# A change to a kernel

A Trainium2 kernel in Tile. Each change is traced through the code before it is run; then its result is given, and at the end why.

## The inputs

From the reference program:

~~~python
D_MODEL = 1024
BATCH = 1
SEQ = 1024
DEPTH = 1
GRID_W = 64
CTX_LEN = 256
D_MIX = D_MODEL
CONV_W = 4
CHUNK = 64
EPS = 1e-6
DA = D_MIX // 4
NH_A = 4
DH_A = DA // NH_A
DB = D_MIX // 2
HEAD_B = 64
NH_B = DB // HEAD_B
NG_B = 2
HPG_B = NH_B // NG_B
D_STATE = 64
DC = D_MIX - DA - DB
NB_C = 4
BW_C = DC // NB_C
RG_C = 8.0
D_FF = 4 * D_MODEL
SPLITS = (DA, DA, DA, DA, 2 * NH_A, 2 * NH_A, DB, DB, NG_B * D_STATE, NG_B * D_STATE, 2 * NH_B, DC, DC)
P_IN = sum(SPLITS)
kernel_name = "hybrid_mlstm_ssd_rglru_prefix_dit_block"
_first_inputs = setup_inputs
_narrow_inputs = setup_inputs
~~~

The reference program's inputs, by name, type and shape:

~~~text
x: float32 [1, 1024, 1024]
c: float32 [1, 1024]
ctx: float32 [1, 256, 1024]
c_ctx: float32 [1024]
w_ada: float32 [1, 1024, 6144]
b_ada: float32 [1, 6144]
g_mix: float32 [1, 1024]
w_in: float32 [1, 1024, 2848]
conv_a_w: float32 [1, 4, 512]
conv_a_b: float32 [1, 512]
b_ig: float32 [1, 2, 4]
b_fg: float32 [1, 2, 4]
g_head_a: float32 [1, 4, 64]
conv_b_w: float32 [1, 4, 768]
conv_b_b: float32 [1, 768]
dt_bias: float32 [1, 2, 8]
a_log: float32 [1, 2, 8]
d_skip: float32 [1, 8]
g_norm_b: float32 [1, 512]
conv_c_w: float32 [1, 4, 256]
conv_c_b: float32 [1, 256]
w_rg: float32 [1, 2, 2, 4, 64, 64]
b_rg: float32 [1, 2, 2, 256]
lam: float32 [1, 2, 256]
w_out: float32 [1, 1024, 1024]
g_mlp: float32 [1, 1024]
w_mlp1: float32 [1, 1024, 4096]
b_mlp1: float32 [1, 4096]
w_mlp2: float32 [1, 4096, 1024]
b_mlp2: float32 [1, 1024]
g_final: float32 [1024]
~~~

## The kernel

This version passes the check below. Parts that the changes do not touch are left out, as marked.

~~~python
from contextlib import ExitStack, contextmanager
import concourse.bass as bass
import concourse.tile as tile
from concourse import mybir
from concourse.masks import make_identity
F32 = mybir.dt.float32
F32R = mybir.dt.float32r
AF = mybir.ActivationFunctionType
ALU = mybir.AluOpType
AX = mybir.AxisListType
PSUM = bass.MemoryType.PSUM
DRAM = bass.MemoryType.DRAM
P = 128
D = 1024
KT = 8
NL = 1024
NC = 256
CO = 1026
FEW = 1282
NEG = -1.0e30
EPS = 1e-6
TINY = 1.2e-38
C_Q, C_K, C_V, C_O = 0, 256, 512, 768
C_IG, C_FG, C_Z, C_XS, C_BS, C_CS = 1024, 1032, 1040, 1552, 2064, 2192
C_DT, C_XR, C_GR = 2320, 2336, 2592
def tok(c):
    return c * P if c < 8 else CO + (c - 8) * P
def body(nc, tc, a, out, dbg=None, stop=None):
    V, S, G, T, SY = nc.vector, nc.scalar, nc.gpsimd, nc.tensor, nc.sync
    dbg = dbg or {}
    est = ExitStack()
    def dump(name, ap):
        if name in dbg:
            SY.dma_start(out=dbg[name], in_=ap)
    def pool(name, bufs=1, side=None, space=None):
        kw = {}
        if side is not None:
            kw["side"] = side
        if space is not None:
            kw["space"] = space
        cm = tc.tile_pool(name=name, bufs=bufs, **kw)
        return cm
    def mm(o, l, r, start=True, stop=True):
        T.matmul(o, l, r, start=start, stop=stop)
    def rstd(w, ss, n, scale):
        v, r, t = w[:, n:2 * n], w[:, 2 * n:3 * n], w[:, 3 * n:4 * n]
        V.tensor_scalar(out=v, in0=ss, scalar1=scale, scalar2=EPS, op0=ALU.mult, op1=ALU.add)
        S.activation(out=t, in_=v, func=AF.Sqrt)
        V.reciprocal(out=r, in_=t)
        V.tensor_tensor(out=t, in0=r, in1=r, op=ALU.mult)
        V.tensor_tensor(out=t, in0=t, in1=v, op=ALU.mult)
        V.tensor_scalar(out=t, in0=t, scalar1=-0.5, scalar2=1.5, op0=ALU.mult, op1=ALU.add)
        V.tensor_tensor(out=r, in0=r, in1=t, op=ALU.mult)
        return r
    @contextmanager
    def low(n=100000):
        with tc.high_priority(offset=-n):
            yield
    x, ctx = a["x"], a["ctx"]
    w_in, w_ada = a["w_in"][0], a["w_ada"][0]
    cst = est.enter_context(pool("cst"))
    yx = est.enter_context(pool("yx"))
    psd = est.enter_context(pool("psd", space=PSUM))
    psx = psd.tile([P, 512], F32, name="psx")
    ident = cst.tile([P, P], F32, name="ident")
    make_identity(nc, ident)
    identR = cst.tile([P, P], F32R, name="identR")
    V.tensor_copy(out=identR, in_=ident)
    ones = cst.tile([P, P], F32, name="ones")
    G.memset(ones, 1.0)
    V1 = cst.tile([P, 102], F32, name="V1")
    V2 = cst.tile([P, 72], F32, name="V2")
    SCL = cst.tile([P, KT, 32], F32, name="SCL")
    G.memset(SCL, 0.0)
    MODC = cst.tile([P, 2, KT, 2], F32, name="MODC")
    MODL = cst.tile([P, 32], F32, name="MODL")
    ACCA = cst.tile([P, 512], F32, name="ACCA")
    GB = cst.tile([P, 1], F32, name="GB")
    ROWB = cst.tile([P, 24], F32, name="ROWB")
    XH = [yx.tile([P, KT, 512], F32R, tag="yx", bufs=5, name=f"xh{i}") for i in range(2)]
    XL = [yx.tile([P, KT, 512], F32R, tag="yx", bufs=5, name=f"xl{i}") for i in range(2)]
    XC = yx.tile([P, 2, KT, NC], F32R, tag="yx", bufs=5, name="xc")
    wst = est.enter_context(pool("wst"))
    gpx = ExitStack()
    gp = gpx.enter_context(pool("gp"))
    drp = est.enter_context(pool("drp", space=DRAM))
    with ExitStack() as st:
        sp = st.enter_context(pool("sp"))
        pst = st.enter_context(pool("pst", space=PSUM))
        VC = sp.tile([16, P], F32, name="VC")
        VR1 = sp.tile([P, P], F32, name="VR1")
        VR2 = sp.tile([P, P], F32, name="VR2")
        ROW = sp.tile([1, 24], F32, name="ROW")
        def rows(dst, r0, ap1d, n):
            S.dma_start(out=dst[r0:r0 + n, :], in_=ap1d.rearrange("(r q) -> r q", q=P))
        b_ada = a["b_ada"][0]
        rows(VC, 0, a["c"][0], 8)
        rows(VC, 8, a["c_ctx"], 8)
        rows(VR1, 0, a["g_mix"][0], 8)
        rows(VR1, 8, b_ada[0:2048], 16)
        S.dma_start(out=VR1[24:32, :], in_=a["conv_c_w"][0].rearrange("j (t q) -> (j t) q", q=P))
        rows(VR1, 32, a["conv_c_b"][0], 2)
        S.dma_start(out=VR1[34:42, :], in_=a["b_rg"][0].rearrange("d g (t q) -> (d g t) q", q=P))
        S.dma_start(out=VR1[42:46, :], in_=a["lam"][0].rearrange("d (t q) -> (d t) q", q=P))
        S.dma_start(out=VR1[46:62, :], in_=a["conv_a_w"][0].rearrange("j (t q) -> (j t) q", q=P))
        rows(VR1, 62, a["conv_a_b"][0], 4)
        S.dma_start(out=VR1[66:90, :], in_=a["conv_b_w"][0].rearrange("j (t q) -> (j t) q", q=P))
        rows(VR1, 90, a["conv_b_b"][0], 6)
        rows(VR1, 96, a["g_norm_b"][0], 4)
        rows(VR2, 0, b_ada[2048:6144], 32)
        rows(VR2, 32, a["g_mlp"][0], 8)
        rows(VR2, 40, a["b_mlp1"][0], 32)
        S.dma_start(out=ROW[:, 0:8], in_=a["d_skip"])
        S.dma_start(out=ROW[:, 8:24], in_=a["a_log"].rearrange("o d h -> o (d h)"))
        S.dma_start(out=VR1[100:102, :], in_=a["g_head_a"][0].rearrange("(j q) k -> j (q k)", q=2))
        G.memset(GB, 0.0)
        for d in range(2):
            for j, (nm, n) in enumerate((("b_ig", 4), ("b_fg", 4), ("dt_bias", 8))):
                S.dma_start(out=GB[d * 32 + 4 * j:d * 32 + 4 * j + n, 0:1], in_=a[nm][0, d].rearrange("(h o) -> h o", o=1))
        pv = pst.tile([P, P], F32, tag="t", bufs=4, name="pvc")
        T.transpose(pv[:, 0:16], VC, ident[0:16, 0:16])
        S.activation(out=SCL[:, :, 0:2], in_=pv[:, 0:16].rearrange("p (e k) -> p k e", e=2), func=AF.Silu)
        pv = pst.tile([P, P], F32, tag="t", bufs=4, name="pv")
        T.transpose(pv[:, 0:102], VR1[0:102, :], ident[0:102, 0:102])
        V.tensor_copy(out=V1, in_=pv[:, 0:102])
        pv = pst.tile([P, P], F32, tag="t", bufs=4, name="pv2")
        T.transpose(pv[:, 0:72], VR2[0:72, :], ident[0:72, 0:72])
        V.tensor_copy(out=V2, in_=pv[:, 0:72])
        pv = pst.tile([P, 512], F32, tag="t", bufs=4, name="pv3")
        mm(pv[:, 0:24], ones[0:1, :], ROW[0:1, :])
        V.tensor_copy(out=ROWB, in_=pv[:, 0:24])
        def xin(j):
            src = x[0, j * P:(j + 1) * P, :] if j < 8 else ctx[0, (j - 8) * P:(j - 7) * P, :]
            t = sp.tile([P, D], F32, tag="xin", bufs=5, name=f"xin{j}")
            SY.dma_start(out=t, in_=src)
            return t
        xt, dgs = {}, {}
        def norm(j):
            t = xt[j]
            sq = sp.tile([P, D], F32, tag="sq", bufs=1, name="sq")
            ss = sp.tile([P, 4], F32, tag="ss", bufs=4, name="ss")
            S.activation(out=sq, in_=t, func=AF.Square, accum_out=ss[:, 0:1])
            rs = rstd(ss, ss[:, 0:1], 1, 1.0 / D)
            dgs[j] = sp.tile([P, P], F32, tag="dg", bufs=5, name="dg")
            V.tensor_scalar(out=dgs[j], in0=ident, scalar1=rs, scalar2=None, op0=ALU.mult)
        groups = [list(range(0, 4)), list(range(8, 10)), list(range(4, 8))]
        def xpose(gi, k):
            pt = pst.tile([P, 512], F32, tag="t", bufs=4, name="pt")
            for i, j in enumerate(groups[gi]):
                mm(pt[:, i * P:(i + 1) * P], xt[j][:, k * P:(k + 1) * P], dgs[j])
            return pt[:, 0:len(groups[gi]) * P]
        def modulate(gi, k, src):
            e = 1 if gi == 1 else 0
            if gi == 1:
                h, l = XC[:, 0, k, :], XC[:, 1, k, :]
            else:
                h, l = XH[gi // 2][:, k, :], XL[gi // 2][:, k, :]
            xm = sp.tile([P, 512], F32, tag="xm", bufs=4, name="xm")[:, 0:len(groups[gi]) * P]
            sc, sh = MODC[:, 1, k, e:e + 1], MODC[:, 0, k, e:e + 1]
            S.activation(out=h, in_=src, func=AF.Identity, scale=sc, bias=sh)
            V.tensor_scalar(out=xm, in0=src, scalar1=sc, scalar2=sh, op0=ALU.mult, op1=ALU.add)
            (G if k % 2 else V).tensor_tensor(out=l, in0=xm, in1=h.bitcast(F32), op=ALU.subtract)
        def ada_half(hf):
            pa = pst.tile([P, 256], F32, tag="pa", bufs=1, name=f"pa{hf}")
            for k in range(KT):
                t = sp.tile([P, 2, 512], F32, tag="ada", bufs=8, name=f"ada{hf}_{k}")
                SY.dma_start(out=t, in_=w_ada[k * P:(k + 1) * P, 0:2048].rearrange("p (s u c) -> p s u c", s=2, u=2)[:, :, hf, :])
                for i in range(4):
                    T.matmul(pa[32 * i:32 * i + 32, :], SCL[:, k, :], t[:, i // 2, (i % 2) * 256:(i % 2) * 256 + 256], start=(k == 0), stop=(k == KT - 1),
                             tile_position=(0, 32 * i))
            ar = sp.tile([P, 256], F32, tag="ar", bufs=2, name=f"ar{hf}")
            V.tensor_copy(out=ar, in_=pa)
            pv = pst.tile([P, 2, P], F32, tag="t", bufs=4, name="pv4")
            for t in range(2):
                T.transpose(pv[:, t, :], ar[:, t * P:(t + 1) * P], ident)
            pvv = pv.rearrange("p t (s u m) -> p s u t m", s=2, u=2)
            c0 = 4 * hf
            for s_ in range(2):
                for e in range(2):
                    V.tensor_tensor(out=MODC[:, s_, c0:c0 + 4, e].rearrange("p (u t) -> p u t", u=2), in0=pvv[:, s_, :, :, e],
                                    in1=V1[:, 8 + 8 * s_ + c0:12 + 8 * s_ + c0].rearrange("p (u t) -> p u t", u=2), op=ALU.add)
            V.scalar_tensor_tensor(out=MODC[:, 1, c0:c0 + 4], in0=MODC[:, 1, c0:c0 + 4], scalar=1.0, in1=V1[:, c0:c0 + 4].unsqueeze(2).broadcast_to([P, 4, 2]),
                                   op0=ALU.add, op1=ALU.mult)
        for j in groups[0]:
            xt[j] = xin(j)
        for j in groups[0]:
            norm(j)
        XN = sp.tile([P, KT, 512], F32, name="XN")
        for k in range(KT):
            S.activation(out=XN[:, k, :], in_=xpose(0, k), func=AF.Copy)
        for hf in range(2):
            ada_half(hf)
            for k in range(4 * hf, 4 * hf + 4):
                modulate(0, k, XN[:, k, :])
        for gi in (2, 1):
            for j in groups[gi]:
                xt[j] = xin(j)
            for j in groups[gi]:
                norm(j)
            for k in range(KT):
                modulate(gi, k, xpose(gi, k))
        dump("V1", V1)
        dump("V2", V2)
        dump("ROWB", ROWB)
        dump("GB", GB[0:48, 0:1])
        dump("xh0", XH[0].bitcast(F32))
        dump("xl0", XL[0].bitcast(F32))
        dump("xc", XC.bitcast(F32))
    if stop == "start":
        est.close()
        return
    class Ring:
        def __init__(self, po, n, cols, name, dt=F32):
            self.t = [po.tile([P, cols], dt, name=f"{name}{i}") for i in range(n)]
            self.i = 0
        def get(self, shape):
            t = self.t[self.i % len(self.t)]
            self.i += 1
            n = 1
            for s_ in shape[1:]:
                n *= s_
            v = t[0:shape[0], 0:n]
            if len(shape) == 3:
                v = v.rearrange("p (a b) -> p a b", a=shape[1])
            elif len(shape) == 4:
                v = v.rearrange("p (a b c) -> p a b c", a=shape[1], b=shape[2])
            return v
    mix = ExitStack()
    kq = mix.enter_context(pool("kq"))
    qT = [kq.tile([P, NL], F32, name=f"qT{j}") for j in range(2)]
    KV = kq.tile([P, 4, 1286], F32, name="KV")
    kT = [KV[:, j, :] for j in range(2)]
    vT = [KV[:, 2 + j, :] for j in range(2)]
    SAt = [kq.tile([P, 1040], F32, name=f"SA{j}") for j in range(2)]
    pmx = ExitStack()
    psm = pmx.enter_context(pool("psm", space=PSUM))
    pT = Ring(psm, 2, 512, "pst")
    pA, pB, pL = (Ring(psm, 1, 512, n_) for n_ in ("psa", "psb", "psl"))
    pAB = (pA, pB)
    HCD = drp.tile([2, P, NL], F32, name="HCD")
    ZD = drp.tile([4, P, NL], F32, name="ZD")
    XSD = drp.tile([4, P, 1282], F32, name="XSD")
    def rhs_x(seg, hl, k):
        if seg == 2:
            return XC[:, hl, k, :]
        return (XH if hl == 0 else XL)[seg][:, k, :]
    def wsplit(name, loads, n, split):
        hs, ls = [], []
        for h in range(2):
            raw = wst.tile([P, 4, n], F32, tag="raw", bufs=2, name=f"wr_{name}{h}")
            for o, c0, w in loads:
                SY.dma_start(out=raw[:, :, o:o + w], in_=w_in[h * 512:(h + 1) * 512, c0:c0 + w].rearrange("(k p) n -> p k n", p=P))
            wh = wst.tile([P, 4, P], F32R, tag="wh", bufs=3, name=f"wh_{name}{h}")
            wl = wst.tile([P, 4, P], F32R, tag="wl", bufs=3, name=f"wl_{name}{h}")
# ... lines 255 to 269 left out
    def proj(name, col, segs, evac, gates=False):
# ... lines 271 to 278 left out
        for grp in ([(0,), (1, 2)] if len(segs) == 3 else [(0,), (1,)]):
            ps = {}
            for seg in grp:
                t = psx if seg == 2 else psd.tile([P, 512], F32, tag="d", bufs=2, name=f"pd_{name}{seg}")
# ... lines 283 to 294 left out
    SEG_L, SEG_A = (0, 1), (0, 1, 2)
    def pads(xp):
        V.memset(xp[:, 0:2], 0.0)
        V.memset(xp[:, 1026:1028], 0.0)
        V.memset(xp[:, 1284:1286], 0.0)
    def conv(xp, dest, n, cw, cb):
        V.tensor_scalar(out=dest[:, 0:n], in0=xp[:, 0:n], scalar1=V1[:, cw[0]:cw[0] + 1], scalar2=V1[:, cb:cb + 1], op0=ALU.mult, op1=ALU.add)
        for j in range(1, 4):
            V.scalar_tensor_tensor(out=dest[:, 0:n], in0=xp[:, j:j + n], scalar=V1[:, cw[j]:cw[j] + 1], in1=dest[:, 0:n], op0=ALU.mult, op1=ALU.add)
    def seg_cols(seg, pad=0):
        return (seg * 512 + pad, seg * 512 + 512 + pad) if seg < 2 else (CO + pad, CO + NC + pad)
    def plain_feature(name, col, segs, dest):
        def ev(seg, ps):
            c0, c1 = seg_cols(seg)
            S.activation(out=dest[:, c0:c1], in_=ps, func=AF.Copy)
        proj(name, col, segs, ev)
    def conv_feature(name, col, segs, cw, cb, xp, dest):
        full = len(segs) == 3
        def ev(seg, ps):
            c0, c1 = seg_cols(seg, 2)
            S.activation(out=xp[:, c0:c1], in_=ps, func=AF.Copy)
        proj(name, col, segs, ev)
        n = FEW if full else NL
        with tc.high_priority():
            conv(xp, dest, n, cw, cb)
            S.activation(out=dest[:, 0:n], in_=dest[:, 0:n], func=AF.Silu)
    IB = gp.tile([P, 8], F32, name="IB")
    V.tensor_reduce(out=IB[0:64], in_=ident[0:64, 0:64].rearrange("p (a h) -> p h a", h=8), axis=AX.X, op=ALU.add)
    IRB = gp.tile([P, 4], F32, name="IRB")
    V.tensor_reduce(out=IRB[0:64], in_=ident[0:64, 0:64].rearrange("p (a e) -> p e a", e=4), axis=AX.X, op=ALU.add)
    IRA = gp.tile([P, 4], F32, name="IRA")
    V.tensor_reduce(out=IRA[0:64], in_=IB[0:64].rearrange("p (j b) -> p j b", b=2), axis=AX.X, op=ALU.add)
    SEL = gp.tile([P, 8], F32, name="SEL")
    V.tensor_reduce(out=SEL[0:64, 0:2], in_=ident[0:64, 0:64].rearrange("p (a s r) -> p s a r", s=2, r=16), axis=AX.XY, op=ALU.add)
    V.tensor_reduce(out=SEL[0:64, 2:4], in_=IB[0:64].rearrange("p (g e) -> p g e", e=4), axis=AX.X, op=ALU.add)
    V.tensor_reduce(out=SEL[0:64, 4:6], in_=IB[0:64].rearrange("p (j b) -> p b j", b=2), axis=AX.X, op=ALU.add)
    SB_ = gp.tile([P, 2, 64], F32R, name="SELB")
    SA_ = gp.tile([P, 2, 2, 64], F32R, name="SELA")
    G.memset(SA_.bitcast(F32), 0.0)
    V.tensor_copy(out=SB_[0:64], in_=SEL[0:64, 2:4].unsqueeze(2).broadcast_to([64, 2, 64]))
    for d in range(2):
        r = slice(32 * d, 32 * d + 32)
        V.tensor_scalar(out=SA_[r, d], in0=SEL[r, 4:6].unsqueeze(2).broadcast_to([32, 2, 64]), scalar1=0.125, scalar2=None, op0=ALU.mult)
    DSK = gp.tile([P, 4], F32, name="DSK")
    for q in range(2):
        V.tensor_copy(out=DSK[64 * q:64 * q + 64], in_=ROWB[64 * q:64 * q + 64, 0:8].rearrange("p (j q) -> p q j", q=2)[:, q])
    MK = [gp.tile([P, P], F32R, name=f"MK{d}") for d in range(2)]
    wA = gp.tile([P, 2, 10, 4], F32, name="wA")
    enA = gp.tile([P, 2, 10, 4], F32, name="enA")
    decA = gp.tile([P, 2, 10, 2], F32, name="decA")
    wB = gp.tile([P, 2, 10, 8], F32, name="wB")
    decB = gp.tile([P, 2, 10, 4], F32, name="decB")
    TXA = gp.tile([P, 8, 64], F32R, name="TXA")
    TXB = gp.tile([P, 8, 64], F32R, name="TXB")
    TRA = gp.tile([P, 8, 64], F32R, name="TRA")
    TRB = gp.tile([P, 8, 64], F32R, name="TRB")
    for t in (TXA, TRA, TRB):
        G.memset(t.bitcast(F32), 0.0)
    nA = gp.tile([P, 16], F32, name="nA")
    CP = gp.tile([P, 24], F32, name="CP")
    SSA = gp.tile([P, 128], F32, name="SSA")
    PR = gp.tile([P, 2, 16], F32, name="PR")
    def gate_math(GR, tri, g1, g2, g3, g4, LR, MR):
        tt = V.tensor_tensor
        TF, TB = tri[:, 0:128], tri[:, 128:256]
        G.affine_select(out=TF, in_=ones, pattern=[[1, P]], base=0, channel_multiplier=-1, compare_op=ALU.is_ge, fill=0.0)
        G.affine_select(out=TB, in_=ones, pattern=[[-1, P]], base=0, channel_multiplier=1, compare_op=ALU.is_ge, fill=0.0)
        TC, TS = [], []
# ... lines 363 to 371 left out
        def sub(t, n, pat, **kw):
            o = off.setdefault(t.name, 0)
            off[t.name] = o + n
            return t[:, o:o + n].rearrange(pat, **kw)
# ... lines 376 to 378 left out
        GT = sub(g1, 640, "p (c j) -> p c j", j=64)
        V.tensor_copy(out=GT[:, :, 0:48], in_=pg[:, 0:480].rearrange("p (c j) -> p c j", j=48))
        cdj = "p (c d j) -> p c d j"
        X = sub(g1, 240, cdj, c=10, d=2)
        Ea = sub(g1, 240, cdj, c=10, d=2)
        U = sub(g2, 240, cdj, c=10, d=2)
        Dd = sub(g2, 240, cdj, c=10, d=2)
        SP = sub(g2, 240, cdj, c=10, d=2)
        LD = sub(g2, 240, cdj, c=10, d=2)
        dcj = "p (d c j) -> p d c j"
        BC = sub(g2, 240, dcj, c=10, d=2)
        dtB = sub(g1, 160, dcj, c=10, d=2)
        BCc = sub(g4, 240, dcj, c=10, d=2)
        SF = sub(g4, 240, dcj, c=10, d=2)
        GX = GT.rearrange("p c (d j) -> p c d j", d=2)
        V.tensor_copy(out=X, in_=GX[:, :, :, 4:16])
        V.tensor_scalar(out=X[:, :, :, 0:4], in0=X[:, :, :, 0:4], scalar1=-1.0, scalar2=None, op0=ALU.mult)
        S.activation(out=U, in_=X, func=AF.Abs)
        S.activation(out=Ea, in_=U, func=AF.Exp, scale=-1.0)
        V.tensor_scalar(out=U, in0=Ea, scalar1=1.0, scalar2=None, op0=ALU.add)
        S.activation(out=SP, in_=U, func=AF.Ln)
        V.tensor_scalar(out=Dd, in0=U, scalar1=-1.0, scalar2=None, op0=ALU.add)
        tt(out=Dd, in0=Ea, in1=Dd, op=ALU.subtract)
        V.reciprocal(out=U, in_=U)
        tt(out=Dd, in0=Dd, in1=U, op=ALU.mult)
        tt(out=SP, in0=SP, in1=Dd, op=ALU.add)
        flat = "p c d j -> p (c d j)"
        V.scalar_tensor_tensor(out=SP.rearrange(flat), in0=X.rearrange(flat), scalar=0.0, in1=SP.rearrange(flat), op0=ALU.max, op1=ALU.add)
        S.activation(out=nA, in_=ROWB[:, 8:24], func=AF.Exp)
        V.tensor_scalar(out=nA, in0=nA, scalar1=-1.0, scalar2=None, op0=ALU.mult)
        V.tensor_scalar(out=LD[:, :, :, 0:4], in0=SP[:, :, :, 0:4], scalar1=-1.0, scalar2=None, op0=ALU.mult)
        tt(out=LD[:, :, :, 4:12], in0=SP[:, :, :, 4:12], in1=nA.rearrange("p (d h) -> p d h", d=2).unsqueeze(1).broadcast_to([P, 10, 2, 8]), op=ALU.mult)
        V.tensor_copy(out=dtB.rearrange("p d c h -> p c d h"), in_=SP[:, :, :, 4:12])
        for dst, tms in ((BC, (TF, TB)), (BCc, TC), (SF, TS)):
# ... lines 413 to 416 left out
        LT = tri[:, 768:1128].rearrange("p (c j) -> p c j", j=36)
# ... lines 418 to 427 left out
        def scan(r0, r1, c0, c1, rev, init):
            f = (lambda t: t[r0:r1, c0:c1][:, ::-1]) if rev else (lambda t: t[r0:r1, c0:c1])
            V.tensor_tensor_scan(out=f(MR), data0=f(LR), data1=f(GR), initial=init, op0=ALU.add, op1=ALU.max)
# ... lines 431 to 439 left out
        BE = sub(g3, 240, dcj, d=2, c=10)
# ... lines 441 to 445 left out
        for d, r in ((0, 127), (1, 0)):
            sel = ident[:, r:r + 1].broadcast_to([P, P])
            mm(pe[:, d * 120:(d + 1) * 120], sel, BC[:, d])
            mm(pe[:, 240 + d * 40:280 + d * 40], sel, M[:, d])
        V.tensor_copy(out=BE.rearrange("p d c j -> p (d c j)"), in_=pe[:, 0:240])
        V.tensor_copy(out=ME.rearrange("p d c j -> p (d c j)"), in_=pe[:, 240:320])
        G.memset(MP, 0.0)
        V.tensor_copy(out=MP[:, 0, 9], in_=ME[:, 0, 8])
        V.tensor_copy(out=MP[:, 0, 0], in_=ME[:, 0, 9])
        V.tensor_copy(out=MP[:, 0, 1:8], in_=ME[:, 0, 0:7])
        V.tensor_copy(out=MP[:, 1, 0:9], in_=ME[:, 1, 1:10])
        b, cs = BC[:, :, :, 0:4], BC[:, :, :, 4:12]
        bc, cc = BCc[:, :, :, 0:4], BCc[:, :, :, 4:12]
        ce = BE[:, :, :, 4:12]
        def split8(dst, base, w, src):
            dv = dst.rearrange("p c (d j) -> p d c j", d=2)
            hi = dv[:, :, :, base:base + w]
            lo = dv[:, :, :, base + 8:base + 8 + w]
            V.tensor_copy(out=hi, in_=src)
            tt(out=lo, in0=src, in1=hi.bitcast(F32), op=ALU.subtract)
# ... lines 466 to 471 left out
        S.activation(out=L1, in_=L1, func=AF.Exp)
# ... lines 473 to 475 left out
        S.activation(out=wA, in_=L2, func=AF.Exp)
        tt(out=MP, in0=MP, in1=ME, op=ALU.subtract)
        tt(out=MP, in0=MP, in1=BE[:, :, :, 0:4], op=ALU.add)
        S.activation(out=MP, in_=MP, func=AF.Exp)
# ... lines 480 to 482 left out
        S.activation(out=enA, in_=M, func=AF.Exp, scale=-1.0)
        split8(TXB, 0, 8, cc[:, :, 0:8])
        V.tensor_scalar(out=tb, in0=cc, scalar1=-1.0, scalar2=None, op0=ALU.mult)
        V.tensor_scalar(out=wB, in0=dtB, scalar1=TINY, scalar2=None, op0=ALU.max)
        S.activation(out=wB, in_=wB, func=AF.Ln)
        tt(out=tb, in0=tb, in1=wB, op=ALU.add)
        split8(TXB, 16, 8, tb[:, :, 0:8])
        S.activation(out=tb, in_=cs, func=AF.Exp)
        split8(TRB, 0, 8, tb[:, :, 0:8])
        S.activation(out=wB, in_=SF[:, :, :, 4:12], func=AF.Exp)
# ... lines 493 to 495 left out
    def lam_prep():
        e, u, l = CP[:, 0:4], CP[:, 4:8], CP[:, 8:12]
        w = CP[:, 12:16]
        lam = V1[:, 42:46]
        S.activation(out=u, in_=lam, func=AF.Abs)
        S.activation(out=e, in_=u, func=AF.Exp, scale=-1.0)
        V.tensor_scalar(out=u, in0=e, scalar1=1.0, scalar2=None, op0=ALU.add)
        S.activation(out=l, in_=u, func=AF.Ln)
        V.tensor_scalar(out=w, in0=u, scalar1=-1.0, scalar2=None, op0=ALU.add)
        V.tensor_tensor(out=w, in0=e, in1=w, op=ALU.subtract)
        V.reciprocal(out=u, in_=u)
        V.tensor_tensor(out=w, in0=w, in1=u, op=ALU.mult)
        V.tensor_tensor(out=l, in0=l, in1=w, op=ALU.add)
        V.tensor_scalar(out=w, in0=lam, scalar1=-1.0, scalar2=0.0, op0=ALU.mult, op1=ALU.max)
        V.tensor_tensor(out=l, in0=l, in1=w, op=ALU.add)
        V.tensor_scalar(out=CP[:, 12:16], in0=l, scalar1=-8.0, scalar2=None, op0=ALU.mult)
        V.tensor_scalar(out=CP[:, 20:24], in0=l, scalar1=8.0, scalar2=None, op0=ALU.mult)
    WRG = SAt[0][:, 0:1024].rearrange("p (m q) -> p m q", q=P)
    def rglru_feature(ft, xp, xc):
        def ev(seg, ps):
            if seg < 2:
                o = xp[:, 2:1026].rearrange("p (c r) -> p r c", r=16)[:, 8 * seg:8 * seg + 8, :]
                S.activation(out=o, in_=ps.rearrange("p (r c) -> p r c", c=64), func=AF.Copy)
            else:
                S.activation(out=xp[:, 1028:1284], in_=ps, func=AF.Copy)
        proj(f"xr{ft}", C_XR + ft * P, SEG_A, ev)
        conv(xp, xc, FEW, [24 + 2 * j + ft for j in range(4)], 32 + ft)
    def rglru(ft, xc, sets, t):
        n = FEW
        for d in range(2):
            for g in range(2):
                bcol = V1[:, 34 + (d * 2 + g) * 2 + ft:35 + (d * 2 + g) * 2 + ft]
                for c0, w in ((0, 512), (512, 512), (1024, 258)):
                    ps = pT.get([P, w])
                    mm(ps, WRG[:, (d * 2 + g) * 2 + ft, :], xc[:, c0:c0 + w])
                    S.activation(out=sets[d][g][:, c0:c0 + w], in_=ps, func=AF.Sigmoid, bias=bcol)
        for d in range(2):
            r, i, av = (t_[:, 0:n] for t_ in sets[d])
            tv = t[:, 0:n]
            col = d * 2 + ft
            S.activation(out=av, in_=r, func=AF.Exp, scale=CP[:, 12 + col:13 + col])
            S.activation(out=r, in_=r, func=AF.Tanh, scale=CP[:, 20 + col:21 + col])
            S.activation(out=tv, in_=av, func=AF.Square)
            V.scalar_tensor_tensor(out=r, in0=tv, scalar=1.0, in1=r, op0=ALU.add, op1=ALU.mult)
            V.tensor_tensor(out=i, in0=i, in1=xc[:, 0:n], op=ALU.mult)
            S.activation(out=r, in_=r, func=AF.Sqrt)
            V.tensor_tensor(out=i, in0=r, in1=i, op=ALU.mult)
            def scan(c0, c1, init):
                f = (lambda z: z[:, c0:c1][:, ::-1]) if d else (lambda z: z[:, c0:c1])
                V.tensor_tensor_scan(out=f(r), data0=f(av), data1=f(i), initial=init, op0=ALU.mult, op1=ALU.add)
            scan(CO, FEW, 0.0)
            scan(0, NL, r[:, FEW - 1:FEW] if d == 0 else r[:, CO:CO + 1])
        hc = sets[0][2][:, 0:NL]
        V.tensor_tensor(out=hc.rearrange("p (r c) -> p c r", c=64), in0=sets[0][0][:, 0:NL].rearrange("p (c r) -> p c r", r=16),
                        in1=sets[1][0][:, 0:NL].rearrange("p (c r) -> p c r", r=16), op=ALU.add)
        SY.dma_start(out=HCD[ft], in_=hc)
    def kqv(xp):
        for j in range(2):
            conv_feature(f"q{j}", C_Q + j * P, SEG_L, [46 + 4 * t + j for t in range(4)], 62 + j, xp, qT[j])
        for j in range(2):
            conv_feature(f"k{j}", C_K + j * P, SEG_A, [46 + 4 * t + 2 + j for t in range(4)], 64 + j, xp, kT[j])
        for j in range(2):
            plain_feature(f"v{j}", C_V + j * P, SEG_A, vT[j])
    class Sub(Ring):
        def __init__(self, tiles):
            self.t = tiles
            self.i = 0
    ada_pos = [0]
    def ada_flush(r):
        pm = psx[:, 0:4]
        for i in range(4):
            mm(pm[:, i:i + 1], ACCA[:, i * P:(i + 1) * P], ones[:, 0:1])
        V.tensor_tensor(out=MODL[:, 4 * r:4 * r + 4], in0=pm, in1=V2[:, 4 * r:4 * r + 4], op=ALU.add)
    def ada_late(n):
        for _ in range(n):
            i = ada_pos[0]
            ada_pos[0] += 1
            r, k = i // KT, i % KT
            if k == 0 and 0 < r <= 8:
                ada_flush(r - 1)
                if r == 8:
                    V.scalar_tensor_tensor(out=MODL[:, 16:24], in0=MODL[:, 16:24], scalar=1.0, in1=V2[:, 32:40], op0=ALU.add, op1=ALU.mult)
            if r >= 8:
                return
            t = wst.tile([P, 512], F32, tag="raw1", bufs=1, name=f"adr{i}")
            SY.dma_start(out=t, in_=w_ada[k * P:(k + 1) * P, 2048 + 512 * r:2560 + 512 * r])
            if k == 0:
                V.tensor_scalar(out=ACCA, in0=t, scalar1=SCL[:, k, 0:1], scalar2=None, op0=ALU.mult)
            else:
                V.scalar_tensor_tensor(out=ACCA, in0=t, scalar=SCL[:, k, 0:1], in1=ACCA, op0=ALU.mult, op1=ALU.add)
    with ExitStack() as st:
        cp = st.enter_context(pool("cp"))
        t_ = [cp.tile([P, 1284 if i else 1286], F32, name=f"cp{i}") for i in range(10)]
        GR = t_[1]
        pads(t_[0])
        def ev_gates(seg, ps):
            c0, c1 = (seg * 512, seg * 512 + 512) if seg < 2 else (1024, 1280)
            S.activation(out=GR[0:48, c0:c1], in_=ps, func=AF.Identity, bias=GB[0:48, 0:1])
        proj("gate", None, SEG_A, ev_gates, gates=True)
        G.memset(WRG, 0.0)
        for hb in range(2):
            SY.dma_start(out=WRG[64 * hb:64 * hb + 64, :, 64 * hb:64 * hb + 64],
                         in_=a["w_rg"][0].rearrange("d g (t hb) c e -> hb c (d g t) e", hb=2)[hb])
        lam_prep()
        rglru_feature(0, t_[0], t_[8])
        gate_math(GR, t_[2], t_[3], t_[4], t_[5], t_[6], t_[7], t_[9])
        sets = ((t_[1], t_[2], t_[3]), (t_[4], t_[5], t_[6]))
        rglru(0, t_[8], sets, t_[7])
        rglru_feature(1, t_[0], t_[9])
        rglru(1, t_[9], sets, t_[7])
        kqv(t_[0])
    abx = ExitStack()
    a2 = mix.enter_context(pool("a2"))
    ab = abx.enter_context(pool("ab", side="right"))
    bT = ab.tile([P, 1286], F32, name="bT")
    cT = ab.tile([P, NL], F32, name="cT")
    xp2 = ab.tile([P, 1286], F32, name="xp2")
    xq = ab.tile([P, 1286], F32, name="xq")
    pads(xp2)
    r2 = Ring(a2, 4, 512, "r2")
    rsp = Ring(a2, 1, 512, "rsp")
    rzk = Ring(ab, 1, 512, "rzk")
    r4 = Ring(ab, 2, 1024, "r4")
    r1 = Ring(ab, 6, 260, "r1")
    r4b = Sub(r4.t + [xp2[:, 0:1024], xq[:, 0:1024]])
    rbd = Ring(ab, 1, 1024, "rbd", F32R)
    rbr = Ring(ab, 1, 512, "rbr", F32R)
    rcol = Ring(ab, 2, P, "rcol", F32R)
    rrow = Ring(ab, 1, P, "rrow")
    rst = Ring(ab, 2, 260, "rst")
    rden = Ring(ab, 2, 8, "rden")
    XB = yx.tile([P, 4096], F32, tag="yx", bufs=5, name="XB")
    SBt = XB[:, 0:2048].rearrange("p (c f) -> p c f", f=256)
    rxk = Sub([XB[:, 2048 + 512 * i:2560 + 512 * i] for i in range(2)])
    rxd = Sub([XB[:, 3072 + 512 * i:3584 + 512 * i] for i in range(2)])
    ORD = ([8, 9, 0, 1, 2, 3, 4, 5, 6, 7], [9, 8, 7, 6, 5, 4, 3, 2, 1, 0])
    def kv_tok(c):
        pt = pT.get([P, 4, P])
        for j in range(2):
            T.transpose(pt[:, j, :], kT[j][:, tok(c):tok(c) + P], ident)
            T.transpose(pt[:, 2 + j, :], vT[j][:, tok(c):tok(c) + P], ident)
        kt = r1.get([P, 256])
        S.activation(out=kt, in_=pt[:, 0:2, :].rearrange("p j t -> p (j t)"), func=AF.Copy)
        vx = r1.get([P, 4, 65])
        G.memset(vx[:, :, 64:65], 1.0)
        S.activation(out=vx[:, :, 0:64], in_=pt[:, 2:4, :].rearrange("p j (q e) -> p (j q) e", q=2), func=AF.Copy)
        return kt, vx
    def mlstm_state(d, c, kt, vx, cur, dst):
        wv = r1.get([P, 4, 65])
        V.tensor_tensor(out=wv, in0=vx, in1=wA[:, d, c, :].unsqueeze(2).broadcast_to([P, 4, 65]), op=ALU.mult)
        U = pT.get([P, 260])
        wf = wv.rearrange("p h e -> p (h e)")
        for j in range(2):
            mm(U[:, j * 130:(j + 1) * 130], kt[:, j * P:(j + 1) * P], wf[:, j * 130:(j + 1) * 130])
        for j in range(2):
            for q in range(2):
                r, cl = slice(64 * q, 64 * q + 64), slice(65 * q, 65 * q + 65)
                us = U[r, j * 130 + 65 * q:j * 130 + 65 * q + 65]
                if cur is None:
                    V.tensor_copy(out=dst[j][r, cl], in_=us)
                else:
                    V.scalar_tensor_tensor(out=dst[j][r, cl], in0=cur[j][r, cl], scalar=decA[r, d, c, j:j + 1], in1=us, op0=ALU.mult, op1=ALU.add)
        return dst
    def run_state():
        t = rst.get([P, 260])
        G.memset(t, 0.0)
        return [t[:, j * 130:j * 130 + 130] for j in range(2)]
    def mlstm_back():
        for j in range(2):
            G.memset(SAt[j], 0.0)
        cur = None
        for c in ORD[1][:9]:
            kt, vx = kv_tok(c)
            n = ORD[1][ORD[1].index(c) + 1]
            dst = [SAt[j][:, n * 130:n * 130 + 130] for j in range(2)] if n < 8 else run_state()
            cur = mlstm_state(1, c, kt, vx, cur, dst)
    def rows_cols(TX, TR, c, nh, IR, nr):
        px = pT.get([P, 2, P])
        T.transpose(px[0:64, 0, :], TX[:, c, :].bitcast(F32), ident)
        T.transpose(px[0:64, 1, :], TR[:, c, :].bitcast(F32), ident)
        col = rcol.get([P, P])
        row = rrow.get([P, P])
        S.activation(out=col[0:64], in_=px[0:64, 0, :], func=AF.Identity, scale=SEL[0:64, 1:2], bias=SEL[0:64, 0:1])
        V.tensor_scalar(out=row[0:64], in0=px[0:64, 0, :], scalar1=SEL[0:64, 0:1], scalar2=SEL[0:64, 1:2], op0=ALU.mult, op1=ALU.add)
        bd = rbd.get([P, nh, P])
        V.tensor_tensor(out=bd[0:64], in0=row[0:64].unsqueeze(1).broadcast_to([64, nh, P]), in1=IB[0:64, 0:nh].unsqueeze(2).broadcast_to([64, nh, P]), op=ALU.mult)
        br = rbr.get([P, nr, P])
        V.tensor_tensor(out=br[0:64], in0=px[0:64, 1, :].unsqueeze(1).broadcast_to([64, nr, P]), in1=IR[0:64, 0:nr].unsqueeze(2).broadcast_to([64, nr, P]), op=ALU.mult)
        return col, bd, br
    def expL(d, col, bd, h0, out, ring=pL):
        ps = ring.get([P, 4, P])
        mm(ps, col[32 * d:32 * d + 32, :], bd[32 * d:32 * d + 32, h0:h0 + 4, :], start=True, stop=False)
        mm(ps, identR, MK[d].unsqueeze(1).broadcast_to([P, 4, P]), start=False, stop=True)
        S.activation(out=out, in_=ps, func=AF.Exp)
    def hA(c):
        return [vT[j][:, c * P:c * P + P].rearrange("p (q e) -> p q e", q=2) for j in range(2)]
    def mlstm_chunk(c, kt, vx, cur):
        t0 = c * P
        col, bd, br = rows_cols(TXA, TRA, c, 4, IRA, 2)
        sp_ = [pAB[q].get([P, 2, P]) for q in range(2)]
        for h in range(4):
            hr = slice(64 * (h % 2), 64 * (h % 2) + 64)
            mm(sp_[h % 2][:, h // 2, :], kT[h // 2][hr, t0:t0 + P], qT[h // 2][hr, t0:t0 + P])
        E = r4.get([P, 8, P])
        for d in range(2):
            expL(d, col, bd, 0, E[:, 4 * d:4 * d + 4])
        for q in range(2):
            for d in range(2):
                e = E[:, 4 * d:4 * d + 4].rearrange("p (j q) t -> p q j t", q=2)[:, q]
                V.scalar_tensor_tensor(out=e, in0=sp_[q], scalar=0.125, in1=e, op0=ALU.mult, op1=ALU.mult)
        pr = pL.get([P, 2, 2, P])
        for d in range(2):
            mm(pr[:, d], SA_[0:64, d], br[0:64])
        qp = r2.get([P, 2, 2, P])
        for j in range(2):
            V.tensor_tensor(out=qp[:, :, j, :], in0=pr[:, :, j, :], in1=qT[j][:, t0:t0 + P].unsqueeze(1).broadcast_to([P, 2, P]), op=ALU.mult)
        hb = r1.get([P, 4, 64])
        ha = hA(c)
        vf = vx.rearrange("p h e -> p (h e)")
        for d in range(2):
            ph = pAB[d].get([P, 260])
            for j in range(2):
                for q in range(2):
                    h = 2 * j + q
                    mm(ph[:, h * 65:h * 65 + 65], E[:, 4 * d + h, :], vf[:, h * 65:h * 65 + 65], start=(h == 0), stop=False)
                st_ = cur[j] if d == 0 else SAt[j][:, c * 130:c * 130 + 130]
                mm(ph[:, j * 130:j * 130 + 130], qp[:, d, j, :], st_, start=False, stop=(j == 1))
            phv = ph.rearrange("p (h e) -> p h e", e=65)
            den = rden.get([P, 8])
            V.tensor_copy(out=den[:, 0:4], in_=phv[:, :, 64])
            V.scalar_tensor_tensor(out=den[:, 4:8], in0=den[:, 0:4], scalar=-1.0, in1=den[:, 0:4], op0=ALU.mult, op1=ALU.max)
            V.tensor_tensor(out=den[:, 4:8], in0=den[:, 4:8], in1=enA[:, d, c, :], op=ALU.max)
            V.reciprocal(out=den[:, 0:4], in_=den[:, 4:8])
            rb = den[:, 0:4].unsqueeze(2).broadcast_to([P, 4, 64])
            if d == 0:
                for j in range(2):
                    V.tensor_tensor(out=ha[j], in0=phv[:, 2 * j:2 * j + 2, 0:64], in1=rb[:, 2 * j:2 * j + 2], op=ALU.mult)
            else:
                V.tensor_tensor(out=hb, in0=phv[:, :, 0:64], in1=rb, op=ALU.mult)
        for j in range(2):
            G.tensor_tensor(out=ha[j], in0=ha[j], in1=hb[:, 2 * j:2 * j + 2], op=ALU.add)
            G.tensor_tensor(out=hb[:, 2 * j:2 * j + 2], in0=ha[j], in1=ha[j], op=ALU.mult)
        V.tensor_reduce(out=SSA[:, 4 * c:4 * c + 4], in_=hb, axis=AX.X, op=ALU.add)
    def mlstm_sweep():
        cur = None
        for i, c in enumerate(ORD[0]):
            kt, vx = kv_tok(c)
            if c < 8:
                mlstm_chunk(c, kt, vx, cur)
            if i < 9:
                cur = mlstm_state(0, c, kt, vx, cur, run_state())
    def mlstm_out():
        rs = rstd(SSA, SSA[:, 0:32], 32, 1.0 / 64).rearrange("p (c h) -> p c h", h=4)
        for j in range(2):
            hv = vT[j][:, 0:1024].rearrange("p (c q e) -> p c q e", q=2, e=64)
            V.tensor_tensor(out=hv, in0=hv, in1=rs[:, :, 2 * j:2 * j + 2].unsqueeze(3).broadcast_to([P, 8, 2, 64]), op=ALU.mult)
            for i in range(2):
                pt = pT.get([P, 4, P])
                for c in range(4):
                    T.transpose(pt[:, c, :], vT[j][:, (4 * i + c) * P:(4 * i + c) * P + P], ident)
                S.activation(out=qT[j][:, i * 512:i * 512 + 512], in_=pt.rearrange("p c t -> p (c t)"), func=AF.Copy, scale=V1[:, 100 + j:101 + j])
    cvb = lambda j: [66 + 6 * t + j for t in range(4)]
    def ssd_features():
        conv_feature("bT", C_BS, SEG_A, cvb(4), 94, xp2, bT)
        for j in range(4):
            conv_feature(f"x{j}", C_XS + j * P, SEG_A, cvb(j), 90 + j, xp2, xq)
            SY.dma_start(out=XSD[j], in_=xq[:, 0:FEW])
        conv_feature("cT", C_CS, SEG_L, cvb(5), 95, xp2, cT)
    def xchunk(c):
        t = rxk.get([P, 4, P])
        SY.dma_start(out=t, in_=XSD[:, :, tok(c):tok(c) + P].rearrange("j p t -> p j t"))
        pt = pT.get([P, 4, P])
        for j in range(4):
            T.transpose(pt[:, j, :], t[:, j, :], ident)
        xt = rxd.get([P, 8, 64])
        S.activation(out=xt.rearrange("p h e -> p (h e)"), in_=pt.rearrange("p j t -> p (j t)"), func=AF.Copy)
        return t, xt
    def scaled(ring, pt, w, d, c):
        t = ring.get([P, 8, 64])
        V.tensor_tensor(out=t, in0=pt, in1=w[:, d, c, :].unsqueeze(2).broadcast_to([P, 8, 64]), op=ALU.mult)
        return t
    def ssd_state(d, c, xw, cur, dst):
# ... lines 778 to 780 left out
        S.activation(out=bt, in_=pb, func=AF.Copy)
        U = pT.get([P, 256])
# ... lines 783 to 786 left out
        else:
            V.tensor_tensor(out=dst.rearrange("p (e q) -> p e q", q=64), in0=cur.rearrange("p (e q) -> p e q", q=64),
                            in1=decB[:, d, c, :].unsqueeze(2).broadcast_to([P, 4, 64]), op=ALU.mult)
            V.tensor_tensor(out=dst, in0=dst, in1=U, op=ALU.add)
        return dst
    def ssd_back():
        cur = None
        for c in ORD[1][:9]:
            _, pt = xchunk(c)
            n = ORD[1][ORD[1].index(c) + 1]
            cur = ssd_state(1, c, scaled(r2, pt, wB, 1, c), cur, SBt[:, n, :] if n < 8 else rst.get([P, 256]))
    YB = [KV[:, j, :] for j in range(4)]
    pL2 = Sub(pL.t + [psx])
    def ssd_chunk(c, xk, xt, cur):
        t0 = c * P
        col, bd, br = rows_cols(TXB, TRB, c, 8, IRB, 4)
        W = [r4b.get([P, 8, P]) for d in range(2)]
        for g in range(2):
# ... lines 805 to 809 left out
            mm(cb, bT[64 * g:64 * g + 64, t0:t0 + P], cT[64 * g:64 * g + 64, t0:t0 + P])
            V.tensor_tensor(out=w[0], in0=w[0], in1=cb.unsqueeze(1).broadcast_to([P, 4, P]), op=ALU.mult)
        CD = []
        for d in range(2):
            pr = pL2.get([P, 4, P])
            mm(pr, SB_[32 * d:32 * d + 32], br[32 * d:32 * d + 32])
            cd = r2.get([P, 4, P])
            V.tensor_tensor(out=cd, in0=pr, in1=cT[:, t0:t0 + P].unsqueeze(1).broadcast_to([P, 4, P]), op=ALU.mult)
            CD.append(cd)
        yb = KV[:, :, t0:t0 + P]
# ... lines 820 to 834 left out
    def ssd_gate(c):
        yb = KV[:, :, c * P:c * P + P]
        zk = rzk.get([P, 4, P])
        SY.dma_start(out=zk, in_=ZD[:, :, c * P:c * P + P].rearrange("j p t -> p j t"))
        G.tensor_tensor(out=yb, in0=yb, in1=zk, op=ALU.mult)
        S.activation(out=zk, in_=yb, func=AF.Square)
        pn = pT.get([P, 8])
        for j in range(4):
            mm(pn[:, 0:1], zk[:, j, :], ones[:, 0:1], start=(j == 0), stop=(j == 3))
        V.tensor_copy(out=PR[:, c // 4, c % 4:c % 4 + 1], in_=pn[:, 0:1])
    def ssd_norm(i):
        rs = rstd(PR[:, i], PR[:, i, 0:4], 4, 1.0 / 512)
        dg = rzk.get([P, 4, P])
        for c in range(4):
            V.tensor_scalar(out=dg[:, c, :], in0=ident, scalar1=rs[:, c:c + 1], scalar2=None, op0=ALU.mult)
        pr = pT.get([P, 512])
        mm(pr, ones, dg.rearrange("p c t -> p (c t)"))
        for j in range(4):
            xs = YB[j][:, i * 512:i * 512 + 512]
            V.scalar_tensor_tensor(out=xs, in0=xs, scalar=V1[:, 96 + j:97 + j], in1=pr, op0=ALU.mult, op1=ALU.mult)
    def ssd_sweep(fill):
        cur = None
# ... lines 857 to 872 left out
    def z_spill():
        for j in range(4):
            def ev(seg, ps, j=j):
                t = rsp.get([P, 512])
                S.activation(out=t, in_=ps, func=AF.Silu)
                SY.dma_start(out=ZD[j, :, seg * 512:seg * 512 + 512], in_=t)
            proj(f"z{j}", C_Z + j * P, SEG_L, ev)
    def gated(name, col, j, func, dst, src=None):
        def ev(seg, ps):
            t = rsp.get([P, 512])
            S.activation(out=t, in_=ps, func=func)
            o = dst[:, seg * 512:seg * 512 + 512]
            if src is not None:
                SY.dma_start(out=o, in_=src[j, :, seg * 512:seg * 512 + 512])
            G.tensor_tensor(out=o, in0=o, in1=t, op=ALU.mult)
        proj(f"{name}{j}", col + j * P, SEG_L, ev)
# ... lines 889 to 894 left out
    YC = [SAt[0], SAt[1]]
    ssd_sweep([lambda j=j: gated("gr", C_GR, j, AF.Gelu_apprx_tanh, YC[j], HCD) for j in range(2)] +
              [lambda j=j: gated("o", C_O, j, AF.Sigmoid, qT[j]) for j in range(2)])
    YALL = qT + YB + YC
# ... lines 899 to 909 left out
    wo = tc.tile_pool(name="wo", bufs=1, side="right", reuse_waits="tile")
    wox = ExitStack()
    wo = wox.enter_context(wo)
    g1B = wo.tile([P, D], F32, name="g1B")
    WH, WL = {}, {}
    def bcast_row(dst, src):
        SY.dma_start(out=dst, in_=src.unsqueeze(0).broadcast_to([P, src.shape[0]]))
    def gate_row(dst, c0, tmp):
        for r in range(2):
            for i in range(4):
                V.tensor_scalar(out=tmp[:, i * P:(i + 1) * P], in0=ident, scalar1=MODL[:, c0 + 4 * r + i:c0 + 4 * r + i + 1], scalar2=None, op0=ALU.mult)
            ps = psd.tile([P, 512], F32, tag="d", bufs=2, name="pgr")
            mm(ps, ones, tmp)
            S.activation(out=dst[:, r * 512:r * 512 + 512], in_=ps, func=AF.Copy)
    raw_n = [0]
    def raw_tile(name):
        raw_n[0] += 1
        if raw_n[0] % 3 == 0:
            return wst.tile([P, 512], F32, tag="raw1", bufs=1, name=name)
        return wst.tile([P, 512], F32, tag="raw", bufs=2, name=name)
    def wo_prep(k, wh, wl):
        WH[k], WL[k] = wh, wl
        for h in range(2):
            c = slice(512 * h, 512 * h + 512)
            raw = raw_tile(f"wor{k}{h}")
            SY.dma_start(out=raw, in_=a["w_out"][0][k * P:(k + 1) * P, c])
            S.activation(out=wh[:, c], in_=raw, func=AF.Copy)
            V.tensor_tensor(out=wl[:, c], in0=raw, in1=wh[:, c].bitcast(F32), op=ALU.subtract)
    KO = (0, 1, 6, 7, 2, 3, 4, 5)
    YH = [yx.tile([P, KT, 512], F32R, tag="yx", bufs=5, name="yh0"), None]
    YL = [yx.tile([P, KT, 512], F32R, tag="yx", bufs=5, name="yl0"), None]
    def y_split(i, k):
        ys = YALL[k][:, i * 512:i * 512 + 512]
        S.activation(out=YH[i][:, k, :], in_=ys, func=AF.Copy)
        V.tensor_tensor(out=YL[i][:, k, :], in0=ys, in1=YH[i][:, k, :].bitcast(F32), op=ALU.subtract)
    for k in KO[:5]:
        y_split(0, k)
        wo_prep(k, wo.tile([P, D], F32R, name=f"woh{k}"), wo.tile([P, D], F32R, name=f"wol{k}"))
    YH[1] = yx.tile([P, KT, 512], F32R, tag="yx", bufs=5, name="yh1")
    YL[1] = yx.tile([P, KT, 512], F32R, tag="yx", bufs=5, name="yl1")
    W34 = yx.tile([P, 4, D], F32R, tag="yx", bufs=5, name="w34")
# ... lines 951 to 959 left out
    X2D = drp.tile([8, P, D], F32, name="X2D")
    p2a = est.enter_context(tc.tile_pool(name="p2a", bufs=1, reuse_waits="tile"))
    X2H = [p2a.tile([P, KT, 512], F32R, name="x0h"), None]
    X2L = [p2a.tile([P, KT, 512], F32R, name="x0l"), None]
    g2B = p2a.tile([P, D], F32, name="g2B")
    p2x = ExitStack()
    p2b = p2x.enter_context(tc.tile_pool(name="p2b", bufs=1, reuse_waits="tile"))
    wo_prep(5, p2b.tile([P, D], F32R, name="woh5"), p2b.tile([P, D], F32R, name="wol5"))
    xn_ = p2b.tile([P, D], F32, tag="xn", bufs=1, name="xng")
# ... lines 969 to 985 left out
    for t in range(8):
        i = t // 4
        if t == 4:
            X2H[1] = yx.tile([P, KT, 512], F32R, tag="yx", bufs=5, name="x1h")
            X2L[1] = yx.tile([P, KT, 512], F32R, tag="yx", bufs=5, name="x1l")
        tc_ = slice((t % 4) * P, (t % 4) * P + P)
        xt_ = p2b.tile([P, D], F32, tag="x2", bufs=2, name=f"x2_{t}")
        SY.dma_start(out=xt_, in_=x[0, t * P:(t + 1) * P, :])
        xn = p2b.tile([P, D], F32, tag="xn", bufs=1, name="xn2")
# ... lines 995 to 1001 left out
        ss = p2b.tile([P, 4], F32, tag="ss", bufs=2, name="ss2")
        S.activation(out=xn, in_=xt_, func=AF.Square, accum_out=ss[:, 0:1])
        rs = rstd(ss, ss[:, 0:1], 1, 1.0 / D)
        V.tensor_scalar(out=xn, in0=xt_, scalar1=rs, scalar2=None, op0=ALU.mult)
        for g in range(2):
# ... lines 1007 to 1009 left out
            xm = p2b.tile([P, 4, P], F32, tag="xm", bufs=1, name="xm")
# ... lines 1011 to 1028 left out
    psm2 = est.enter_context(tc.tile_pool(name="psm2", bufs=1, space=PSUM, reuse_waits="tile"))
    wox.close()
    ml = est.enter_context(tc.tile_pool(name="ml", bufs=1, side="right", reuse_waits="tile"))
    hl = est.enter_context(tc.tile_pool(name="hl", bufs=1, reuse_waits="tile"))
    ACC = [yx.tile([P, 4, D], F32, tag="yx", bufs=5, name=f"acc{i}") for i in range(2)]
    HHT = yx.tile([P, 4, D], F32R, tag="yx", bufs=5, name="hht")
    rhh = Sub([HHT[:, i, :] for i in range(4)])
    rB = ml.tile([P, D], F32, name="rB")
    bcast_row(rB, a["b_mlp2"][0])
    G.tensor_tensor(out=rB, in0=rB, in1=g2B, op=ALU.mult)
# ... lines 1039 to 1041 left out
        G.tensor_tensor(out=ac, in0=ac, in1=rB, op=ALU.add)
    w1, w2 = a["w_mlp1"][0], a["w_mlp2"][0]
    NB = 8
    for b in range(NB):
        HH, HL, W2H, W2L = {}, {}, {}, {}
        for f in range(4):
            ff = (b * 4 + f) * P
            hs, ls = [], []
            for h in range(2):
                raw = wst.tile([P, 4, P], F32, tag="raw", bufs=2, name="w1r")
                SY.dma_start(out=raw, in_=w1[h * 512:(h + 1) * 512, ff:ff + P].rearrange("(k p) n -> p k n", p=P))
                wh = wst.tile([P, 4, P], F32R, tag="wh", bufs=3, name="w1h")
                wl = wst.tile([P, 4, P], F32R, tag="wl", bufs=3, name="w1l")
# ... lines 1055 to 1059 left out
            HL[f] = hl.tile([P, 2, 512], F32R, tag="hl", bufs=4, name="hl")
            for i in range(2):
                ps = psd.tile([P, 512], F32, tag="d", bufs=2, name="pm1")
# ... lines 1063 to 1067 left out
                r = ml.tile([P, 512], F32, tag="relu", bufs=2, name="relu")
# ... lines 1069 to 1072 left out
        for f in range(4):
            for h in range(2):
                c = slice(512 * h, 512 * h + 512)
                raw = wst.tile([P, 512], F32, tag="raw1", bufs=1, name="w2r")
                SY.dma_start(out=raw, in_=w2[(b * 4 + f) * P:(b * 4 + f + 1) * P, c])
                V.tensor_tensor(out=raw, in0=raw, in1=g2B[:, c], op=ALU.mult)
                W2H[f, h] = ml.tile([P, 512], F32R, tag="w2h", bufs=8, name="w2h")
                W2L[f, h] = ml.tile([P, 512], F32R, tag="w2l", bufs=8, name="w2l")
# ... lines 1081 to 1085 left out
        for t in range(8):
            i, tc_ = t // 4, slice((t % 4) * P, (t % 4) * P + P)
            ac = ACC[i][:, t % 4, :]
            for h in range(2):
                c = slice(512 * h, 512 * h + 512)
                ps = psm2.tile([P, 512], F32, tag="m", bufs=5, name="pm2")
# ... lines 1092 to 1096 left out
            if b == NB - 1:
                ss = ml.tile([P, 4], F32, tag="ss3", bufs=2, name="ss3")
                sq = hl.tile([P, D], F32, tag="sq3", bufs=1, name="sq3")
# ... lines 1100 to 1104 left out
_INS = ["x", "c", "ctx", "c_ctx", "w_ada", "b_ada", "g_mix", "w_in", "conv_a_w", "conv_a_b", "b_ig", "b_fg", "g_head_a",
        "conv_b_w", "conv_b_b", "dt_bias", "a_log", "d_skip", "g_norm_b", "conv_c_w", "conv_c_b", "w_rg", "b_rg", "lam",
        "w_out", "g_mlp", "w_mlp1", "b_mlp1", "w_mlp2", "b_mlp2", "g_final"]
def kernel(**inputs):
# ... lines 1109 to 1113 left out
    for name in _INS:
        v = _np.ascontiguousarray(inputs[name])
        arrays[f"in_{name}_dram"] = v
        args[name] = nc.dram_tensor(f"in_{name}_dram", v.shape, mybir.dt.from_np(v.dtype), kind="ExternalInput").ap()
    o = nc.dram_tensor("out_0_dram", (1, NL, D), F32, kind="ExternalOutput").ap()
# ... lines 1119 to 1123 left out
~~~

## The check

Each version is built for the chip and then run in the instruction-level simulator with its race detector on. The run must end, and the outputs must be finite and agree with the reference within bounds. A version can fail by a data race, a semaphore race, a deadlock, NaN or inf, wrong values, a read of memory that it has not written, or a refusal by the build. The simulator fills memory that was never written with NaN and refuses most reads of bytes that still belong to an earlier tile. Tile gives a tile its slot at its first write; tiles of one tag take their slots in the order in which the code first writes them, while other ready work may be reordered; a deadlock over slots is found when the kernel is built.

## Change 1, to the kernel above

~~~diff
--- before.py
+++ after.py
@@ -43,14 +43,9 @@
     def mm(o, l, r, start=True, stop=True):
         T.matmul(o, l, r, start=start, stop=stop)
     def rstd(w, ss, n, scale):
-        v, r, t = w[:, n:2 * n], w[:, 2 * n:3 * n], w[:, 3 * n:4 * n]
+        v, r = w[:, n:2 * n], w[:, 2 * n:3 * n]
         V.tensor_scalar(out=v, in0=ss, scalar1=scale, scalar2=EPS, op0=ALU.mult, op1=ALU.add)
-        S.activation(out=t, in_=v, func=AF.Sqrt)
-        V.reciprocal(out=r, in_=t)
-        V.tensor_tensor(out=t, in0=r, in1=r, op=ALU.mult)
-        V.tensor_tensor(out=t, in0=t, in1=v, op=ALU.mult)
-        V.tensor_scalar(out=t, in0=t, scalar1=-0.5, scalar2=1.5, op0=ALU.mult, op1=ALU.add)
-        V.tensor_tensor(out=r, in0=r, in1=t, op=ALU.mult)
+        G.tensor_scalar(out=r, in0=v, scalar1=-0.5, scalar2=None, op0=ALU.pow)
         return r
     @contextmanager
     def low(n=100000):
~~~

### Trace

1. The diff has one hunk, in `rstd`. The slice `t = w[:, 3 * n:4 * n]` goes. The ScalarE `Sqrt`, the VectorE `reciprocal` and four VectorE refinement ops go. One instruction comes in: `G.tensor_scalar(out=r, in0=v, scalar1=-0.5, scalar2=None, op0=ALU.pow)`, on GpSimd. Buffers: columns `n:2n` (`v`) and `2n:3n` (`r`) of the caller's `w`. No tag, pool, PSUM bank or shape changes.

2. Callers and memory spaces. `norm(j)` passes `ss`, an `sp.tile([P, 4], F32, tag="ss", bufs=4)`, n = 1: v is column 1, r is column 2. `mlstm_out` passes `SSA`, [P, 128], n = 32: v is 32:64, r is 64:96. `ssd_norm(i)` passes `PR[:, i]`, 16 columns, n = 4: v is 4:8, r is 8:12. The mixing tail passes `ss2`, n = 1. The last MLP block allocates `ss3`, with its use left out. Every printed `w` comes from an SBUF pool (`sp`, `gp`, `p2b`, `ml`). GpSimd cannot touch PSUM, and neither operand is there, so that bar is not met.

3. Does any caller read column `3n:4n` afterwards? `norm` uses `rs` as `scalar1` of `V.tensor_scalar(out=dgs[j], ...)`. `mlstm_out` rearranges the returned 32 columns to (c h) with h=4, giving [P, 8, 4]. `ssd_norm` takes `rs[:, c:c + 1]`, c = 0..3. None touches `t`; an unwritten column with no reader does no harm.

4. Are the bytes of `v` written first? `V.tensor_scalar(out=v, in0=ss, scalar1=scale, scalar2=EPS, op0=ALU.mult, op1=ALU.add)` writes all n columns. For `SSA`, the eight chunks write `4 * c:4 * c + 4`, c = 0..7, thus 0:32. For `PR[:, i]`, `ssd_gate` writes `c % 4` of half `c // 4`, thus 0:4. The accumulators in `norm` and the tail write column 0. Inputs are complete, subject to the order of calls in the unseen sweep, which the change leaves alone.

5. Ordering: could GpSimd read `v` before VectorE has landed it, or VectorE read `r` early? V writes v, G reads v and writes r, V reads r as a pointer scalar or tensor. These are tile accesses that Tile tracks, and it generates the semaphores for read-after-write across engines. In `norm`, `ss` rotates over 4 slots; the release of each tile depends on all its accessors, GpSimd now among them. Over j = 0,1,2,3 four slots fill, and j = 4 waits for the first tile's accessors. No cycle arises, since `dgs` for j = 0 needs only r of j = 0.

6. GpSimd queue: are neighbours able to block? In `modulate`, odd k puts the subtraction on G; it depends on `xm` and `h`, hence on MODC from `ada_half`. The first group's four `norm` calls precede those in code. For groups 2 and 1, `norm` precedes the `xpose` of its own group, and earlier G work depends only on earlier groups. In `ssd_norm`, G's `yb` products precede the squares that feed PR. The order agrees with dependency, so a hang finds no footing.

7. Consecutive Pool instructions: the Trainium skill's GPSIMD page warns that a Pool instruction reading partitions that another core wrote in the prior one needs a wait. Here each instruction works partition by partition, and its source comes from VectorE, so that hazard is absent.

8. Values: v = mean square + 1e-6, at least 1e-6, so positive. v to the power -0.5 is the reciprocal square root; at v = 1 it is 1, at 1e-6 it is 1000. No negative base, no zero base, hence no NaN. The old refinement improved a ScalarE root; the power is computed directly. In a simulator the fp32 error should be a few units in the last place, far below anything the split-F32R design tolerates.

9. Is the instruction legal? `scalar1` is an immediate, `scalar2=None` has precedent on V throughout. Operands are fp32 SBUF with unit step, and start columns are multiples of 4 bytes. Whether the build takes `ALU.pow` in a GpSimd `tensor_scalar` the Trainium skill does not say; its pages name elementwise ops on that engine generally. This is the one open question, and the printed lines give no refusal.

10. Other effects: ScalarE loses a `Sqrt`, so fewer table switches; nothing waited on the deleted instructions except through `t` and `r`, and `r` has a new producer. The unseen `ss3` use and `ssd_sweep` cannot be checked, but use the same helper.

11. Weighing: data flow, coverage and order all close. The riskiest new access is GpSimd's read of `v` and write of `r`, closed by Tile's tracking of the `w` tile across V and G. The remaining risk is a refusal of the power op on that engine. The forecast is a pass.

Verdict before the run: it passes the check (chance of passing: 82 in 100).

### Result

The version was refused by the build.

~~~text
AssertionError: tensor_scalar on nc.gpsimd: op0=pow and op1=bypass must each be one of bypass, add, subtract, mult, max, min, is_equal, is_gt, is_ge, is_le, is_lt, the Pool engine's TENSOR_SCALAR op set (neuron-cc: NCC_IXCG966 "Instruction engine check failed (Pool)"; a bit-vector op pair is a Vector-engine-only form there, NCC_IBIR766). not_equal and the bit-vector ops run on nc.vector.tensor_scalar; divide, pow, mod and abs_max on neither engine's tensor_scalar
  line 1115, in kernel: body(nc, tc, args, o)
  line 182, in body: norm(j)
  line 138, in norm: rs = rstd(ss, ss[:, 0:1], 1, 1.0 / D)
  line 48, in rstd: G.tensor_scalar(out=r, in0=v, scalar1=-0.5, scalar2=None, op0=ALU.pow)
~~~

## Why change 1 failed

Another version passed the same check. Against the failing version:

~~~diff
--- before.py
+++ after.py
@@ -45,7 +45,7 @@
     def rstd(w, ss, n, scale):
         v, r = w[:, n:2 * n], w[:, 2 * n:3 * n]
         V.tensor_scalar(out=v, in0=ss, scalar1=scale, scalar2=EPS, op0=ALU.mult, op1=ALU.add)
-        G.tensor_scalar(out=r, in0=v, scalar1=-0.5, scalar2=None, op0=ALU.pow)
+        G.tensor_tensor(out=r, in0=v, in1=MHALF[0:v.shape[0]].broadcast_to([v.shape[0], n]), op=ALU.pow)
         return r
     @contextmanager
     def low(n=100000):
@@ -63,12 +63,14 @@
     V.tensor_copy(out=identR, in_=ident)
     ones = cst.tile([P, P], F32, name="ones")
     G.memset(ones, 1.0)
-    V1 = cst.tile([P, 102], F32, name="V1")
+    V1 = cst.tile([P, 103], F32, name="V1")
     V2 = cst.tile([P, 72], F32, name="V2")
     SCL = cst.tile([P, KT, 32], F32, name="SCL")
     G.memset(SCL, 0.0)
     MODC = cst.tile([P, 2, KT, 2], F32, name="MODC")
     MODL = cst.tile([P, 32], F32, name="MODL")
+    MHALF = V1[:, 102:103]
+    G.memset(MHALF, -0.5)
     ACCA = cst.tile([P, 512], F32, name="ACCA")
     GB = cst.tile([P, 1], F32, name="GB")
     ROWB = cst.tile([P, 24], F32, name="ROWB")
@@ -117,7 +119,7 @@
         S.activation(out=SCL[:, :, 0:2], in_=pv[:, 0:16].rearrange("p (e k) -> p k e", e=2), func=AF.Silu)
         pv = pst.tile([P, P], F32, tag="t", bufs=4, name="pv")
         T.transpose(pv[:, 0:102], VR1[0:102, :], ident[0:102, 0:102])
-        V.tensor_copy(out=V1, in_=pv[:, 0:102])
+        V.tensor_copy(out=V1[:, 0:102], in_=pv[:, 0:102])
         pv = pst.tile([P, P], F32, tag="t", bufs=4, name="pv2")
         T.transpose(pv[:, 0:72], VR2[0:72, :], ident[0:72, 0:72])
         V.tensor_copy(out=V2, in_=pv[:, 0:72])
@@ -618,7 +620,7 @@
     rcol = Ring(ab, 2, P, "rcol", F32R)
     rrow = Ring(ab, 1, P, "rrow")
     rst = Ring(ab, 2, 260, "rst")
-    rden = Ring(ab, 2, 8, "rden")
+    rden = Ring(ab, 1, 8, "rden")
     XB = yx.tile([P, 4096], F32, tag="yx", bufs=5, name="XB")
     SBt = XB[:, 0:2048].rearrange("p (c f) -> p c f", f=256)
     rxk = Sub([XB[:, 2048 + 512 * i:2560 + 512 * i] for i in range(2)])
~~~

The change put `G.tensor_scalar(out=r, in0=v, scalar1=-0.5, scalar2=None, op0=ALU.pow)` into `rstd`. The message states the rule: on `nc.gpsimd`, both ops of a `tensor_scalar` must come from a short list (bypass, add, subtract, mult, max, min, is_equal, is_gt, is_ge, is_le and is_lt). Here op1 is bypass, which is on the list; `pow` is not. The assertion fires while the kernel is being traced, at the first call reached: `norm(j)` for the first j of `groups[0]`, through `rs = rstd(ss, ss[:, 0:1], 1, 1.0 / D)`. The later callers, among them `mlstm_out`, `ssd_norm` and the loop that passes `ss2`, were never traced. The message adds that pow is on neither engine's `tensor_scalar`, so moving the line to `V` would also be refused.

The repair changes the instruction form: `G.tensor_tensor(out=r, in0=v, in1=MHALF[...]..., op=ALU.pow)`. The exponent becomes a second tensor operand, so `V1` grows to 103 columns, `G.memset(MHALF, -0.5)` fills column 102, and the copy from `pv` is narrowed to `V1[:, 0:102]`, which keeps that column intact and the shapes equal. This removes the illegal instruction rather than hiding it, and the passing run shows that the builder takes pow in that form. The diff also cuts `rden` from two tiles to one; that line comes after the call that raised the assertion, so it plays no part in the refusal.

On a chip. The build refuses this version, so no program exists and nothing reaches a chip.

The trace in hindsight. Step 9 went wrong. It reached the right question, whether the build takes `ALU.pow` in a GpSimd `tensor_scalar`. It then wrote that "the printed lines give no refusal" and step 11 forecast a pass, so a missing rule was counted as permission. The support offered, that skill pages name elementwise ops on GpSimd, says nothing of which ALU ops an instruction form accepts.

The printed code gave a warning, though not the rule: no other printed line uses `ALU.pow` on any engine. The `rstd` of the kernel before the change builds its inverse root from `Sqrt`, `V.reciprocal` and mult and add ops. Every printed GpSimd arithmetic line is a `tensor_tensor` with mult, add or subtract; no printed `G.tensor_scalar` exists before the change. The precedent cited for `scalar2=None` was on `V` alone. The op list itself is printed in the message.

Steps 2 to 4 agree with the printed code. Step 6 places the `yb` products in `ssd_norm`; they are printed in `ssd_gate`, a slip that has no bearing on the refusal. Step 8's arithmetic never ran.

To carry over. When a change moves an ALU op to another engine or into another instruction form, check that exact triple of engine, form and op against a stated op set; `pow` is refused in `tensor_scalar` on GpSimd and, by the message, on the Vector engine, while the GpSimd `tensor_tensor` form passed here.
